# A change to a kernel

A Trainium2 kernel in raw Bass. Each change is traced through the code before it is run; then its result is given, and at the end why.

## The inputs

From the reference program:

~~~python
D_MODEL = 1024
BATCH = 1
SEQ = 512
DEPTH = 2
DEC_BATCH = 8
DEC_SEQ = 1
PAST_LEN = 2048
PAGE_SIZE = 128
N_MIXERS = 2
N_NSA_LAYERS = (DEPTH + 1) // 2
N_GLA_LAYERS = DEPTH // 2
NSA_HEADS = 16
NSA_HEAD_DIM = D_MODEL // NSA_HEADS
NSA_KV_HEADS = 4
NSA_GROUP = NSA_HEADS // NSA_KV_HEADS
NSA_Q_COLS = NSA_HEADS * NSA_HEAD_DIM
NSA_KV_COLS = 2 * NSA_KV_HEADS * NSA_HEAD_DIM
NSA_GATE_OFF = NSA_Q_COLS + 3 * NSA_KV_COLS
NSA_PROJ = NSA_GATE_OFF + 3 * NSA_HEADS
CMP_BLK = 64
SEL_BLK = 64
N_SEL = 16
WINDOW = 512
WIN_Q_BLK = 128
SEL_Q_BLK = 32
ATTN_SCALE = NSA_HEAD_DIM ** -0.5
ROPE_THETA = 10000.0
NEG_INF = -1e30
SEL_FORCE = 1e4
GLA_HEADS = 4
GLA_DK = D_MODEL // 2
GLA_DV = D_MODEL
GLA_DK_HEAD = GLA_DK // GLA_HEADS
GLA_DV_HEAD = GLA_DV // GLA_HEADS
GLA_RANK = 16
GLA_TAU = 16.0
GLA_CHUNK = 32
GLA_SCALE = GLA_DK_HEAD ** -0.5
GLA_PROJ = 2 * GLA_DK + 2 * GLA_DV + GLA_RANK
D_FF = -(-8 * D_MODEL // (3 * 256)) * 256
DN_ALPHA = (2.0 * DEPTH) ** 0.25
~~~

The reference program's inputs, by name, type and shape:

~~~text
x_prompt: float32 [1, 512, 1024]
x_sample: float32 [8, 1, 1024]
cache_cmp_kv: float32 [1, 160, 128, 2, 4, 64]
cache_slc_kv: float32 [1, 160, 128, 2, 4, 64]
cache_win_kv: float32 [1, 8, 512, 2, 4, 64]
state_gla: float32 [1, 8, 4, 128, 256]
page_table: int32 [8, 16]
nsa_w_in: float32 [1, 1024, 2608]
nsa_b_gate: float32 [1, 48]
nsa_pe_cmp: float32 [1, 64, 2, 64]
nsa_w_cmp1: float32 [1, 64, 2, 64, 64]
nsa_w_cmp2: float32 [1, 2, 64, 64]
nsa_w_out: float32 [1, 1024, 1024]
gla_w_in: float32 [1, 1024, 3088]
gla_w_gate2: float32 [1, 16, 512]
gla_b_gate2: float32 [1, 512]
gla_norm_g: float32 [1, 1024]
gla_w_out: float32 [1, 1024, 1024]
ffn_w_gu: float32 [2, 1024, 5632]
ffn_w_down: float32 [2, 2816, 1024]
ln_g: float32 [2, 2, 1024]
ln_b: float32 [2, 2, 1024]
~~~

## The kernel

This version passes the check below. Parts that the changes do not touch are left out, as marked.

~~~python
from collections import namedtuple
from contextlib import ExitStack
import numpy as np
import concourse.bass as bass
from concourse import mybir
ALU = mybir.AluOpType
ACT = mybir.ActivationFunctionType
AX = mybir.AxisListType
F32 = mybir.dt.float32
F32R = mybir.dt.float32r
I32 = mybir.dt.int32
BF16 = mybir.dt.bfloat16
# ... lines 13 to 16 left out
SEQ = 512
# ... lines 18 to 21 left out
ROWS = [P] * TILES + [NB]
# ... lines 23 to 28 left out
R = 4
# ... lines 30 to 43 left out
CH = 32
# ... lines 45 to 51 left out
QB, SUBP, DEPTH, SP_B, VB_SP = 4, 2, 3, 3, 8
class Chain:
    def __init__(self, eng, sem):
        self.eng, self.sem, self.n = eng, sem, 0
# ... lines 56 to 71 left out
ROW_UNIT = 32
ROW_SHARE = (0, 14, 20, ROW_UNIT)
def row_pages(eng, S, p, by):
    return [eng.value_load(S["pt"][0:1, p * ROW_UNIT + m:p * ROW_UNIT + m + 1], min_val=0, max_val=N_POOL - 1)
            for m in range(ROW_SHARE[by], ROW_SHARE[by + 1])]
def phase_project(nc, io, ps, xT, X, S, cst):
# ... lines 78 to 88 left out
    with ExitStack() as ctx:
        def sb(name, shape, dt=F32):
            return ctx.enter_context(nc.sbuf_tensor(name, shape, dt))
        def sem(name):
            return cst["sems"].new(name)
# ... lines 94 to 98 left out
        by_sin, by_cos = (nc.alloc_sbuf_tensor_at("by_" + n, [P, 2, NTOK], F32, offset=S["rows_at"] + (16 + 8 * i) * NTOK)
                          for i, n in enumerate(("sin", "cos")))
        LATE = -(-32 * NTOK // 1024)
        w1, pt = S["w1"], S["pt"]
# ... lines 103 to 130 left out
        def arrived(u):
# ... lines 132 to 138 left out
        def take_natural(copy, br, t, done):
            n = br * NT + t
            for a, dst in enumerate(natural(br)):
                ins = copy(dst[0:ROWS[t], t, :], ps[0:ROWS[t], 6 + n % 2, a * 256:a * 256 + 256])
            ins.then_inc(done, 1)
        def first_page(sp, m):
            page = sp.value_load(pt[0:1, m:m + 1], min_val=0, max_val=N_POOL - 1)
            sp.dma_start(S["rows0"][:, m].rearrange("p g d -> p (g d)"),
                         io["cache_cmp"][0].rearrange("n t a g d -> n t a (g d)")[bass.ds(page, 1), :, 0, :]
                         .rearrange("n t x -> (n t) x")).then_inc(cst["rows0_in"], 16)
        @block.sync
        def _(sp):
# ... lines 151 to 176 left out
            for br in range(3):
# ... lines 178 to 181 left out
                for a, src in enumerate(natural(br)):
# ... lines 183 to 189 left out
        def _(pool):
# ... lines 191 to 198 left out
            def x_low(n):
                t, hf = n // 2, n % 2
                pool.wait_ge(xh_done, n + 1)
                part = (slice(None), slice(4 * hf, 4 * hf + 4), slice(t * P, t * P + ROWS[t]))
                nc.gpsimd.tensor_tensor(X[1][part], xT[part], X[0][part].bitcast(F32), ALU.subtract).then_inc(xl_done, 1)
# ... lines 204 to 211 left out
            for u in range(NU):
                if u + SLOTS < NU:
                    take_low(u + SLOTS)
                if u in ROPED:
                    i = ROPED.index(u)
# ... lines 217 to 223 left out
        def _(pe):
# ... lines 225 to 256 left out
                        src = S["kT"][:, br, f, :] if br < 2 and f < 2 else kvT[:, f, :]
                        ins = nc.tensor.transpose(ps[0:ROWS[t], 6 + n % 2, f * P:(f + 1) * P],
                                                  src[:, t * P:t * P + ROWS[t]], cst["ident"][:])
                    ins.then_inc(nat_done, 1)
            for u in range(NU):
                pe.wait_ge(low_done, u + 1)
                if u >= 2:
                    pe.wait_ge(raw_done, u - 1)
                for hf in range(2):
                    if u == 0:
                        pe.wait_ge(xl_done, (FIRST, 2 * NT)[hf])
                    out = ps[:, 2 * (u % 2) + hf, 0:HALF]
                    c = slice(hf * HALF, (hf + 1) * HALF)
                    for k in range(KT):
                        nc.tensor.matmul(out, high[:, u % SLOTS, k, :], X[0][:, k, c], start=(k == 0), stop=False)
                        nc.tensor.matmul(out, high[:, u % SLOTS, k, :], X[1][:, k, c], start=False, stop=False)
                        ins = nc.tensor.matmul(out, low[:, u % SLOTS, k, :], X[0][:, k, c], start=False,
                                               stop=(k == KT - 1))
                ins.then_inc(proj_done, 1)
                if u - 1 in ROPED:
                    swap_halves(ROPED.index(u - 1))
                if u in NATURAL:
                    turn(NATURAL[u])
            pe.wait_ge(w_in[NU % RAWS], arrived(NU))
            pe.wait_ge(raw_done, NU - 1)
            for t in range(NT):
                for k in range(KT):
                    ins = nc.tensor.matmul(ps[0:ROWS[t], 0, t * 48:(t + 1) * 48], xT[:, k, t * P:t * P + ROWS[t]],
                                           raw[:, NU % RAWS, k, 0:48], start=(k == 0), stop=(k == KT - 1))
            ins.then_inc(gate_mm, 1)
            turn(2)
        @block.scalar
        def _(act):
            def round_high(u):
                if u >= SLOTS:
                    act.wait_ge(proj_done, u - SLOTS + 1)
                act.wait_ge(w_in[u % RAWS], arrived(u))
                nc.scalar.copy(high[:, u % SLOTS], raw[:, u % RAWS]).then_inc(high_done, 1)
            def naturals(br):
                for t in (1, 3):
                    act.wait_ge(nat_done, br * NT + t + 1)
                    take_natural(nc.scalar.copy, br, t, nat_act)
            for n in range(2 * NT):
                t, hf = n // 2, n % 2
                if n == FIRST:
                    round_high(0)
                act.wait_ge(xT_done, n + 1)
                part = (slice(None), slice(4 * hf, 4 * hf + 4), slice(t * P, t * P + ROWS[t]))
                nc.scalar.copy(X[0][part], xT[part]).then_inc(xh_done, 1)
            for u in range(1, SLOTS):
                round_high(u)
            for u in range(NU):
                if u in NATURAL:
                    naturals(NATURAL[u])
                act.wait_ge(proj_done, u + 1)
                b, f = (u - QT) // 4, (u - QT) % 4
                if b >= 1 and f < 2:
                    act.wait_ge(rope_done, QT + 2 * (b - 1) + f + 1)
                if b >= 1 and f >= 2:
                    act.wait_ge(nat_done, NT * b)
                nc.scalar.copy(halves(target(u)), ps[:, 2 * (u % 2):2 * (u % 2) + 2, 0:HALF]).then_inc(raw_done, 1)
                if u + SLOTS < NU:
# ... lines 319 to 328 stand in the diff
            nc.scalar.activation(S["gates"][:, 0:TILES, :], gpre[:, 0:TILES, :], ACT.Sigmoid).then_inc(gate_done, 1)
            nc.scalar.activation(S["gates"][0:NB, TILES, :], gpre[0:NB, TILES, :], ACT.Sigmoid).then_inc(gate_done, 1)
            naturals(2)
        @block.vector
        def _(dve):
            for n in range(2 * NT):
                t, hf = n // 2, n % 2
                dve.wait_ge(xtr_done, n + 1)
                src = ps[:, 4 + n % 4, :].rearrange("p (k t) -> p k t", k=4)[:, :, 0:ROWS[t]]
                nc.vector.tensor_copy(xT[:, hf * 4:hf * 4 + 4, t * P:t * P + ROWS[t]], src).then_inc(xT_done, 1)
            dve.wait_ge(tab_in, 48)
            def naturals(br):
                for t in (0, 2, 4):
                    dve.wait_ge(nat_done, br * NT + t + 1)
                    take_natural(nc.vector.tensor_copy, br, t, nat_dve)
            def rotate(i):
                dve.wait_ge(swap_done, i + 1)
                if i >= 2:
                    dve.wait_ge(rope_done, i - 1)
                nc.vector.tensor_tensor(halves(by_sin[:, i % 2]), ps[:, 4:6, 0:HALF], halves(rope[:, 1 if i < QT else 3]),
                                        ALU.mult).then_inc(sin_done, 1)
                dve.wait_ge(sin_done, i + 1)
                dve.wait_ge(cos_done, i + 1)
                nc.vector.tensor_tensor(roped(ROPED[i]), by_sin[:, i % 2], by_cos[:, i % 2], ALU.add).then_inc(rope_done, 1)
            for u in range(NU):
                if u - 1 in ROPED:
                    rotate(ROPED.index(u - 1))
                if u in NATURAL:
                    naturals(NATURAL[u])
            dve.wait_ge(gate_mm, 1)
            pg = ps[:, 0, 0:NT * 48].rearrange("p (t n) -> p t n", n=48)
            nc.vector.tensor_tensor(gpre[:, 0:TILES, :], pg[:, 0:TILES, :], bg[:].unsqueeze(1).to_broadcast([P, TILES, 48]),
                                    ALU.add).then_inc(gate_pre, 1)
            nc.vector.tensor_tensor(gpre[0:NB, TILES, :], pg[0:NB, TILES, :], bg[0:NB, :], ALU.add).then_inc(gate_pre, 1)
            naturals(2)
            dve.wait_ge(rope_done, len(ROPED))
            dve.wait_ge(raw_done, QT)
            dve.wait_ge(qz_zero, 1)
            for a in range(2):
                own = slice(64 * a, 64 * a + 64)
                q = S["qT"][own, :, SEQ:NTOK].rearrange("p (j r) b -> p j r b", j=2)
                for u in range(2):
                    dst = S["qs"][64 * u:64 * u + 64].rearrange("p b (j a r) -> p a j r b", j=2, a=2)[:, a]
                    for j in range(2):
                        nc.vector.tensor_copy(dst[:, j], q[:, j])
                for j in range(2):
                    h0 = 8 * j + 4 * a
                    nc.vector.tensor_copy(S["qz"][own, j, :, h0:h0 + 4].rearrange("p b r -> p r b"),
                                          S["qrT"][own, 4 * j:4 * j + 4, SEQ:NTOK])
            for br in range(2):
                nc.vector.tensor_copy(S["knew"][:, br], S["kT"][:, br, :, SEQ:NTOK])
def phase_compress(nc, io, ps, S, cst):
    QP, SHARE = ROW_UNIT, ROW_SHARE
    PARTS = NB * PAGES // QP
    EXTRA = TILES
    COLS = QP * G
    XC = EXTRA * G
    NALL = NB * PAGES * G + XC
# ... lines 387 to 394 stand in the diff
    def taken(n):
        return COLS + XC * (n in EX)
    with ExitStack() as ctx:
        def sb(name, shape, dt=F32):
            return ctx.enter_context(nc.sbuf_tensor(name, shape, dt))
        def sem(name):
            return cst["sems"].new(name)
        rows = (S["rows0"], sb("rows", [P, QP, G, D]))
        flat = [nc.alloc_sbuf_tensor_at("flat%d" % i, [P, 2, CD, WIDE], F32, offset=S["xT_at"] + 8 * CD * WIDE * i)
                for i in range(RING - 1)] + [sb("flat%d" % (RING - 1), [P, 2, CD, WIDE])]
        w1 = S["w1"]
        w2 = sb("w2", [P, D])
        hid = nc.alloc_sbuf_tensor_at("hid", [P, 2, NALL], F32, offset=cst["raw_at"])
        pe_bias = sb("pe_bias", [P, 2])
        pt = S["pt"]
        MAXC = COLS + XC
# ... lines 411 to 417 stand in the diff
        bias_done, ck_done, ckx_done = sem("bias_done"), sem("ck_done"), sem("ckx_done")
        kp = sb("kp", [P, 2, 32])
        sT = nc.alloc_sbuf_tensor_at("sT", [P, G, SEQ], F32, offset=S["naturals_at"])
        mx, sm = sb("mx_p", [P, NP4]), sb("sm_p", [P, NP4])
        sp_, vp = S["p_cmp"], S["vp"]
        vch = sem("p2_vchain")
        kp_zero, sT_done, sT_ready = sem("kp_zero"), sem("sT_done"), sem("sT_ready")
        ckx_ready, kp_ready, vp_done, vp_ready, s_done, s_taken, e_ready, e_done = (
            sem(n) for n in ("ckx_ready", "kp_ready", "vp_done", "vp_ready", "s_prompt", "s_taken", "shifted_prompt",
# ... lines 427 to 438 stand in the diff
            if n % 2 and n + 1 < len(UN):
                S["next_pages"][by] = row_pages(eng, S, (n + 1) // 2, by)
        def rows_there(eng, n):
# ... lines 442 to 453 stand in the diff
            if n in EX:
                for f in range(2):
                    src = S["cmpn"][:, 0:TILES, c * G * D:(c + 1) * G * D].rearrange("p t (g e) -> p e t g", g=G)
                    copy(dst[:, f, :, COLS:COLS + XC].rearrange("p e (t g) -> p e t g", g=G),
                         src[:, f * (D // 2) + CD * j:f * (D // 2) + CD * (j + 1)])
                copy(dst[:, :, :, PEC], S["pe_cmp"][:, c].rearrange("p (f e) -> p f e", f=2)[:, :, CD * j:CD * (j + 1)])
            src = rows[n % 2][:].rearrange("p s g (f e) -> p f e (s g)", f=2)
            copy(dst[:, :, :, 0:COLS], src[:, :, CD * j:CD * (j + 1), :]).then_inc(done, 1)
# ... lines 462 to 468 stand in the diff
                sp.dma_start(S[name][:], io[name + "_tab"]).then_inc(cst["att_tab"], 16)
            sp.wait_ge(cst["cmp_out"], 16 * 4)
# ... lines 471 to 477 stand in the diff
                c = UN[n][0]
                own = slice(64 * c, 64 * c + 64)
                act.wait_ge(pre_done, n + 1)
                if n >= 1:
# ... lines 482 to 505 stand in the diff
            sigmoid(len(UN) - 1)
        @block.vector
        def _(dve):
            ch = Chain(dve, vch)
            s4 = sp_[:].rearrange("p (t h) n -> p t h n", t=TILES)
            def new_keys():
                dve.wait_ge(ckx_done, 1)
                dve.wait_ge(kp_zero, 1)
                for c in range(2):
                    nc.vector.tensor_copy(S["ckT"][:, c, NALL - XC:NALL], ps[:, 6 + c, 0:XC]).then_inc(ckx_ready, 1)
                dve.wait_ge(ckx_ready, 2)
                for dup in range(2):
                    for hf in range(2):
                        src = S["ckT"][64 * hf:64 * hf + 64, 0, NALL - XC:NALL].rearrange("p (t j a) -> p a j t", j=2, a=2)[:, dup]
                        dst = kp[64 * dup:64 * dup + 64, :, 0:NPB].rearrange("p j (t u) -> p j t u", u=2)[:, :, :, hf]
                        nc.vector.tensor_copy(dst, src).then_inc(kp_ready, 1)
            def new_values():
                dve.wait_ge(vp_done, 1)
                nc.vector.tensor_copy(vp[:], ps[0:TILES * G, 7, P:2 * P]).then_inc(vp_ready, 1)
            def shift_scores():
                dve.wait_ge(pm_in, 16 * 2)
                dve.wait_ge(s_done, 1)
                for t in range(TILES):
                    src = ps[:, 4 + t, :].rearrange("p (h n) -> p h n", h=HEADS)[:, :, 0:NPB]
                    nc.vector.tensor_tensor(s4[:, t], src, S["pm_add"][:, t, :].unsqueeze(1).to_broadcast([P, HEADS, NPB]),
                                            ALU.add).then_inc(s_taken, 1)
                dve.wait_ge(s_taken, TILES)
                ch.step(nc.vector.tensor_reduce(mx[:], sp_[:], AX.X, ALU.max))
                nc.vector.tensor_tensor(sp_[:], sp_[:], mx[:].unsqueeze(2).to_broadcast([P, NP4, NPB]),
                                        ALU.subtract).then_inc(e_ready, 1)
            def prompt_softmax():
                dve.wait_ge(e_done, 1)
                for t in range(TILES):
                    ch.step(nc.vector.tensor_tensor(s4[:, t], s4[:, t],
                                                    S["pm_01"][:, t, :].unsqueeze(1).to_broadcast([P, HEADS, NPB]), ALU.mult))
                ch.step(nc.vector.tensor_reduce(sm[:], sp_[:], AX.X, ALU.add))
                ch.step(nc.vector.tensor_scalar(sm[:], sm[:], 1e-30, None, ALU.max))
                ch.step(nc.vector.reciprocal(sm[:], sm[:]))
                ch.step(nc.vector.tensor_tensor(sm[:].rearrange("p (t h) -> p t h", t=TILES),
                                                sm[:].rearrange("p (t h) -> p t h", t=TILES),
                                                S["gates"][:, 0:TILES, 0:HEADS], ALU.mult))
                ch.step(nc.vector.tensor_tensor(sp_[:], sp_[:], sm[:].unsqueeze(2).to_broadcast([P, NP4, NPB]), ALU.mult))
            def sides(n):
                c, p = UN[n]
                own, far = slice(64 * c, 64 * c + 64), slice(64 - 64 * c, 128 - 64 * c)
                bank = ps[:, 2 * (n % 2):2 * (n % 2) + 2, :]
                return own, far, bank
            def activate(n):
                c, p = UN[n]
                own, far, bank = sides(n)
                dve.wait_ge(chunk_done, CH * (n + 1))
                if n:
                    dve.wait_ge(pre_done, n)
                if p == 0:
                    nc.vector.tensor_copy(pe_bias[own, 1:2], bank[far, 0, PEC:PEC + 1]).then_inc(bias_done, 1)
                    dve.wait_ge(bias_done, 2 * c + 1)
                    nc.vector.tensor_tensor(pe_bias[own, 0:1], bank[own, 0, PEC:PEC + 1], pe_bias[own, 1:2],
                                            ALU.add).then_inc(bias_done, 1)
                nc.vector.tensor_copy(other[own, :, 0:taken(n)], bank[far, :, 0:taken(n)]).then_inc(other_done, 1)
                dve.wait_ge(other_done, n + 1)
                dve.wait_ge(bias_done, 2 * c + 2)
                if n:
                    dve.wait_ge(hid_done, n)
                nc.vector.scalar_tensor_tensor(out=pre[own, :, 0:taken(n)], in0=bank[own, :, 0:taken(n)], scalar=pe_bias[own, 0:1],
                                               in1=other[own, :, 0:taken(n)], op0=ALU.add, op1=ALU.add).then_inc(pre_done, 1)
            def finish(n):
                c, p = UN[n]
                own, far, bank = sides(n)
                dve.wait_ge(sig_done, n + 1)
                dve.wait_ge(pre_done, n + 1)
                if n in EX:
                    nc.vector.tensor_tensor(hid[own, :, NALL - XC:NALL], pre[own, :, COLS:COLS + XC], sig[own, :, COLS:COLS + XC],
                                            ALU.mult)
                nc.vector.tensor_tensor(hid[own, :, p * COLS:(p + 1) * COLS], pre[own, :, 0:COLS],
# ... lines 580 to 586 stand in the diff
                    if j == 3 and n:
                        finish(n - 1)
                    if j == 3 and n == 4:
                        new_values()
                if n == 3:
                    new_keys()
                if n == 5:
                    shift_scores()
                if n == 6:
                    prompt_softmax()
            activate(len(UN) - 1)
            finish(len(UN) - 1)
            for c in range(2):
                dve.wait_ge(ck_done, 1)
                nc.vector.tensor_copy(S["ckT"][:, c, 0:NALL - XC], ps[:, 4 + c, 0:NALL - XC])
        @block.tensor
        def _(pe):
            def new_blocks():
                pe.wait_ge(w2_in, 32)
                pe.wait_ge(hid_done, len(EX))
                for hf in range(2):
                    for c in range(2):
                        half = slice(64 * c, 64 * c + 64)
                        ins = nc.tensor.matmul(ps[64 * hf:64 * hf + 64, 6 + c, 0:XC], w2[half, :], hid[half, hf, NALL - XC:NALL],
                                               start=True, stop=True, tile_position=(64 * c, 64 * hf))
                ins.then_inc(ckx_done, 1)
            def prompt_values():
                pe.wait_ge(ckx_ready, 2)
                nc.tensor.transpose(ps[0:TILES * G, 7, P:2 * P], S["ckT"][:, 1, NALL - XC:NALL],
                                    cst["ident"][:]).then_inc(vp_done, 1)
            def prompt_scores():
                pe.wait_ge(kp_ready, 4)
                pe.wait_ge(vp_ready, 1)
                for j in range(2):
                    for r in range(R):
                        for u in range(2):
                            a = slice(64 * u, 64 * u + 64)
                            ins = nc.tensor.matmul(ps[32 * r:32 * r + 32, 4 + 2 * j + u, :], kp[a, j, :],
                                                   S["qT"][a, R * j + r, 0:SEQ], start=True, stop=True,
                                                   tile_position=(64 * u, 32 * r))
                    ins.then_inc(sT_done, 1)
            def turn_scores():
                pe.wait_ge(sT_ready, G)
                for t in range(TILES):
                    for g in range(G):
                        ins = nc.tensor.transpose(ps[:, 4 + t, g * P:(g + 1) * P], sT[:, g, t * P:(t + 1) * P], cst["ident"][:])
                ins.then_inc(s_done, 1)
            beside = {(3, 4): new_blocks, (4, 0): prompt_values, (4, 6): prompt_scores, (5, 2): turn_scores}
            for n, (c, p) in enumerate(UN):
                m = PEC + 1 if n in EX else COLS
                if p == 0:
                    pe.wait_ge(cst["w1_in"][c], 32)
                if n >= 2:
                    pe.wait_ge(pre_done, n - 1)
                for j in range(CH):
# ... lines 642 to 648 stand in the diff
                                half = slice(64 * hf, 64 * hf + 64)
                                ins = nc.tensor.matmul(ps[64 * far:64 * far + 64, 2 * (n % 2) + hf, 0:m],
                                                       w1[half, c, CD * j + e + D // 2 * far, :], flat[k % RING][half, far, e, 0:m],
                                                       start=(j == 0 and e == 0), stop=(j == CH - 1 and e == CD - 1),
                                                       tile_position=(64 * hf, 64 * far))
                    ins.then_inc(chunk_done, 1)
            pe.wait_ge(hid_done, len(UN))
            pe.wait_ge(s_taken, TILES)
            for hf in range(2):
                for c in range(2):
                    half = slice(64 * c, 64 * c + 64)
                    ins = nc.tensor.matmul(ps[64 * hf:64 * hf + 64, 4 + c, 0:NALL - XC], w2[half, :], hid[half, hf, 0:NALL - XC],
                                           start=True, stop=True, tile_position=(64 * c, 64 * hf))
            ins.then_inc(ck_done, 1)
def load_pages(eng, io, S, i, step, batches, arrived, free=None):
    kind, q, s = step
    a, slot = 0 if kind == "k" else 1, i % DEPTH
    pt, ring = S["pt"], S["ring"]
    pages = []
    if s < PAGES // SUBP:
        at = [(q * QB + b) * PAGES + s * SUBP + m for b in batches for m in range(SUBP)]
        pages = [eng.value_load(pt[0:1, x:x + 1], min_val=0, max_val=N_POOL - 1) for x in at]
    if free is not None:
        free(eng)
    cache = io["cache_slc"][0].rearrange("n t a g d -> n t a (g d)")
    wcache = io["cache_win"][0].rearrange("b (w p) a g d -> b p w a (g d)", p=P)
    for n, b in enumerate(batches):
        if s < PAGES // SUBP:
            for m in range(SUBP):
                eng.dma_start(ring[:, slot, b, m, :],
                              cache[bass.ds(pages[n * SUBP + m], 1), :, a, :].rearrange("n t x -> (n t) x"))\
                    .then_inc(arrived[slot], 16)
        else:
            w = (s - PAGES // SUBP) * SUBP
            eng.dma_start(ring[:, slot, b], wcache[q * QB + b, :, w:w + SUBP, a, :]).then_inc(arrived[slot], 32)
def diagonal_v(eng, S, heads, arrived):
    npb = SEQ // BLK
    for h in heads:
        for u in range(2):
            eng.dma_start(S["vb"][h * npb + u:(h + 1) * npb:2, h, :],
                          S["vp"][h // R:TILES * G:G, u * D:(u + 1) * D]).then_inc(arrived, 16)
def phase_cmp_attention(nc, io, ps, S, cst):
    NPB = SEQ // BLK
    COLS = NB * PAGES * G
    with ExitStack() as ctx:
        def sb(name, shape, dt=F32):
            return ctx.enter_context(nc.sbuf_tensor(name, shape, dt))
        def sem(name):
            return cst["sems"].new(name)
        vp, sp_, vb, pT = S["vp"], S["p_cmp"], S["vb"], S["pT"]
        ss = sb("ss", [P, 2, COLS])
        mxs, nmx, sms = sb("mxs", [P, 1]), sb("nmx", [P, 1]), sb("sms", [P, 1])
        psT = sb("psT", [P, 8, NB, 32])
        vn = sb("vn", [P, 4, P])
        imp = sb("imp", [NB * G, NBLK])
        gt = sb("gt", [NB * G, NBLK, NBLK])
        eq = sb("eq", [NB * G, NBLK, NBLK])
        rank = sb("rank", [NB * G, NBLK])
        sel = sb("sel", [NB * G, NBLK])
        vch, vb_zero = sem("p3_vchain0"), sem("vb_zero")
        pT_done, pT_ready = sem("pT_prompt"), sem("pT_in_sbuf")
# ... lines 710 to 813 left out
def phase_attention(nc, io, ps, X, S, cst, next_units):
# ... lines 815 to 829 left out
    TLAG, VLAG, EB = 4, 5, 4
# ... lines 831 to 837 left out
    for n in range(U + VLAG + 1):
        prompt.append(("qk", n, 0, 2.2 * width(n) / 1000 if n < U else 0.0))
        if TLAG <= n < U + TLAG:
            for f, part in enumerate(blocks(n - TLAG)):
                prompt.append(("turn", n - TLAG, f, 0.11 * len(part)))
# ... lines 843 to 883 left out
    FILL = {step: f for f, step in enumerate(x for x in ORDER if x[0] in ("turn", "keys", "probs", "back"))}
    LAST_SCORES = max(at for at, x in enumerate(ORDER) if x[0] == "scores")
    SWITCH = next(at for at, x in enumerate(ORDER) if at > LAST_SCORES and x[0] == "pv" and UN[x[1]][2] == 0)
    NEAR = {x[1] for at, x in enumerate(ORDER) if at < SWITCH and x[0] == "pv"}
# ... lines 888 to 890 left out
    SCORES_TO = {x: sum(y[0] == "scores" for y in ORDER[0:at]) for at, x in enumerate(ORDER) if x[0] == "pv"}
    PAIRS_TO = {x: sum(y[0] == "pv" and UN[y[1]][2] == 1 for y in ORDER[0:at])
                for at, x in enumerate(ORDER) if x[0] == "scores"}
    WHOLE_AT = {}
    for at, x in enumerate(ORDER):
# ... lines 896 to 904 left out
    with ExitStack() as ctx:
        def sb(name, shape, dt=F32):
            return ctx.enter_context(nc.sbuf_tensor(name, shape, dt))
        def sem(name):
            return cst["sems"].new(name)
# ... lines 910 to 923 left out
        pTs = [nc.alloc_sbuf_tensor_at("pTs%d" % q, [P, NPG, P], F32, offset=S[at])
               for q, at in enumerate(("qT_at", "naturals_at"))]
# ... lines 926 to 955 left out
        def load(eng, i, batches, arrived):
# ... lines 957 to 961 left out
            load_pages(eng, io, S, i, STEPS[i], batches, arrived, free)
# ... lines 963 to 973 left out
        def _(pool):
            def scale(n):
                w = width(n)
                pool.wait_ge(rg_ready, n + 1)
                part = e[n % EB][:, :, 0:w]
                nc.gpsimd.tensor_tensor(part, part, rg[:, n % 4].unsqueeze(2).to_broadcast([P, 2, w]), ALU.mult)\
# ... lines 980 to 986 left out
        def _(pe):
# ... lines 988 to 1005 left out
            def turn(n, f):
                pe.wait_ge(scaled, n + 1)
                b = fill(("turn", n, f))
                for x, (a, k) in enumerate(blocks(n)[f]):
# ... lines 1010 to 1140 left out
        def take(eng, copy, step):
# ... lines 1142 to 1144 left out
            if kind == "turn":
                if n >= 2:
                    eng.wait_ge(ppv_done, n - 1)
                part = blocks(n)[f]
                x = sum(len(b) for b in blocks(n)[0:f])
                ins = copy(pT[:, n % 2, x:x + len(part), :].rearrange("p k n -> p (k n)"), src[:, 0:len(part) * P])
# ... lines 1151 to 1194 left out
        def _(dve):
# ... lines 1196 to 1215 left out
            def out_low(n):
                p, t, _ = UN[n]
                dve.wait_ge(o_high, n // 2 + 1)
                part = (slice(None), p, slice(t * P, (t + 1) * P))
                dve.wait_ge(o_done, n // 2 + 1)
                nc.vector.scalar_tensor_tensor(out=X[1][part], in0=o_raw[:, n // 2 % 2], scalar=1.0,
                                               in1=X[0][part].bitcast(F32), op0=ALU.mult, op1=ALU.subtract)
# ... lines 1223 to 1264 left out
            def take_back(q):
                step = ("back", q, 0)
                dve.wait_ge(fill_done, FILL[step] + 1)
                for low in range(2):
                    for a in range(2):
                        src = ps[own(a), bank(step), 0:P].rearrange("p (b x) -> p b x", x=32)[:, :, 0:HEADS]
                        src = src.rearrange("p b (j a r) -> p a j r b", j=2, a=2)[:, a]
                        for j in range(2):
                            part = (own(a), slice(R * j, R * j + R), slice(SEQ + q * QB, SEQ + (q + 1) * QB))
                            if low:
                                ins = nc.vector.tensor_tensor(X[1][part], src[:, j], X[0][part].bitcast(F32), ALU.subtract)
                            else:
                                ins = nc.vector.tensor_copy(X[0][part], src[:, j])
# ... lines 1278 to 1316 left out
LAST_ROWS = tuple((t * P, t * P + n) for t, n in enumerate(ROWS))
LAST_ORDER = (0, 1, 3, 2, 4)
RANK = {t: n for n, t in enumerate(LAST_ORDER)}
RAW, RING, AHEAD, BEGUN, LOADED = 4, 8, 2, 4, 6
# ... lines 1321 to 1329 left out
class Walk:
    def __init__(self, stages, bounds, begun):
        self.units, self.passes, self.norms, self.first = [], [], [], []
        for s, (units, head, tail) in enumerate(stages):
# ... lines 1334 to 1347 left out
        self.end = {p: i for i, p in enumerate(self.passes)}
# ... lines 1349 to 1351 left out
        self.others = [i - g for i, g in enumerate(self.gates)]
        self.ups = [kinds[:i].count("up") for i in range(self.n + 1)]
    def cast_at(self, i):
        if i < 0:
            return range(min(RING, len(self.units)))
        u, hf = self.passes[i]
        return [u + RING] if hf == 1 and u + RING < len(self.units) else []
    def hidden_at(self, u, k, hf):
        stage = max(s for s, at in enumerate(self.first) if at <= u)
        return self.ups[self.end[(self.first[stage - 1] + 2 * k + 1, hf)]] + 1
    def norm_at(self, i, after):
        return [n for n, (_, _, e) in enumerate(self.norms) if min(e + after, self.n - 1) == i]
# ... lines 1364 to 1368 left out
def paired(t):
    return isinstance(t.W, tuple)
# ... lines 1371 to 1378 left out
def phase_trunk(nc, io, ps, cst, name, xT, X, H, stages, bounds, store, early=0, cast=0, begun=0, moved=None, then=None):
# ... lines 1380 to 1386 left out
    TURN = -NU % RING if then is not None else 0
    hidden_read = max(i for i, (u, _) in enumerate(passes) if units[u].src == "h")
    src = {"x": X, "h": H}
    bank0 = BANK0 if begun else 0
    with ExitStack() as ctx:
        def sb(n, shape, dt=F32):
            return ctx.enter_context(nc.sbuf_tensor(n + "_" + name, shape, dt))
        def sem(n):
            return cst["sems"].new(n + "_" + name)
        raw, w_in = cst["raw"], cst["w_in"][name]
        own = sb("w_own", [P, RING - AHEAD, 2, KT, P], F32R)
# ... lines 1398 to 1413 left out
        def arrived(u):
            return sum(64 if paired(units[v]) else 16 for v in range(u % RAW, u + 1, RAW))
        def high(u):
            s = (u + TURN) % RING
            return cst["w_high"][:, s] if s < AHEAD else (kept if s < BEGUN else own)[:, s - AHEAD, 0]
        def low(u):
            s = (u + TURN) % RING
# ... lines 1421 to 1426 left out
        def last_in(s):
            return max(u for u in range(NU) if (u + TURN) % RING == s)
# ... lines 1429 to 1460 left out
        def _(sp):
# ... lines 1462 to 1464 left out
            for u, t in enumerate(units):
# ... lines 1466 to 1510 left out
        def _(pe):
# ... lines 1512 to 1537 left out
            def turned_part(t, some):
                for k in some:
# ... lines 1540 to 1558 left out
            for n, (_, hf, e) in enumerate(norms):
# ... lines 1560 to 1563 left out
            for i, (u, hf) in enumerate(passes):
                t = units[u]
                for n, (_, _, e) in enumerate(norms):
# ... lines 1567 to 1597 left out
            for n, (_, _, e) in enumerate(norms):
# ... lines 1599 to 1605 left out
        def _(act):
            def round_high(u):
                k = units[u].kc
                if u >= RING:
                    made(act, walk.end[(u - RING, 1)])
                act.wait_ge(w_in[u % RAW], arrived(u))
# ... lines 1612 to 1694 left out
        def _(dve):
# ... lines 1696 to 1737 left out
            for i, (u, hf) in enumerate(passes):
# ... lines 1739 to 1797 left out
                for n in norm_at(i, 2):
                    w = width(norms[n][1])
                    dve.wait_ge(squared, 2 * n + 2)
                    for q, half in enumerate((4, 2, 1)):
# ... lines 1802 to 1824 left out
def phase_gla(nc, io, ps, xT, X, T, cst, r_units, next_units):
    NT = len(ROWS)
    NCH = SEQ // CH
    CPT = P // CH
# ... lines 1829 to 1834 left out
    BY_DVE = (1, 2, 3)
# ... lines 1836 to 1841 left out
    for b in range(NB):
# ... lines 1843 to 1848 left out
        if b in (0, 1, 3, 4, 6):
            ORDER.append(("pass", 8 + (0, 1, 3, 4, 6).index(b)))
# ... lines 1851 to 1886 left out
    with ExitStack() as ctx:
        def sb(name, shape, dt=F32):
            return ctx.enter_context(nc.sbuf_tensor("g_" + name, shape, dt))
        def sem(name):
            return cst["sems"].new("g_" + name)
# ... lines 1892 to 1954 left out
        def taken(eng, step, f=0):
            at, n = BANK[FILL[step] + f]
            eng.wait_ge(fill_out[at], n + 1)
        def evicted(eng, i):
            if i in BY_DVE:
                eng.wait_ge(r_dve, BY_DVE.index(i) + 1)
            else:
                eng.wait_ge(r_act, i + 1 - sum(j < i for j in BY_DVE))
# ... lines 1963 to 1967 left out
        def filled(eng, step, f=0):
# ... lines 1969 to 1976 left out
        def arrived(u):
# ... lines 1978 to 2046 left out
        def _(pe):
# ... lines 2048 to 2066 left out
            def low_rank():
                pe.wait_ge(cst["tabs_in"], 16)
                for f, c in enumerate((slice(0, SEQ), slice(SEQ, NTOK))):
# ... lines 2070 to 2126 left out
            def update(u):
# ... lines 2128 to 2134 left out
                for c in range(CPT):
                    if u:
                        pe.wait_ge(st_done, 8 * (u - 1) + 2 * (c + 1))
                    rr = slice(c * CH, (c + 1) * CH)
                    for s in range(2):
                        h = 2 * hp + s
                        ins = nc.tensor.matmul(ps[:, 2 + c, s * 256:(s + 1) * 256], ksn[rr, t, h, :],
                                               v[rr, t, h * 256:(h + 1) * 256], start=True, stop=True,
                                               tile_position=(c * CH, 0))
                    ins.then_inc(kv_done, 1)
            def output(t):
                taken(pe, ("att", t))
                pe.wait_ge(st_done, 8 * (2 * t + 2))
                for hp in range(2):
                    at = fill(("o", t), hp)
                    for s in range(2):
# ... lines 2151 to 2153 left out
                        for c in range(CPT):
                            j = t * CPT + c
                            if j:
                                ins = nc.tensor.matmul(ps[c * CH:(c + 1) * CH, at, dv], q[:, h, j * CH:(j + 1) * CH],
                                                       st[:, (j - 1) % SLOTS, h, :], start=False, stop=True,
                                                       tile_position=(0, c * CH), skip_group_check=True)
# ... lines 2160 to 2217 left out
        def _(act):
            ch = Chain(act, ach)
            def round_high(u):
                act.wait_ge(mm_done, 2 * (u - AHEAD) + 2)
                act.wait_ge(w_in[u % RAW], arrived(u))
                nc.scalar.copy(high[:, u % AHEAD], raw[:, u % RAW]).then_inc(high_done, 1)
            for step in ORDER:
                kind, n = step
                if kind == "pass":
                    u, hf = PASSES[n]
                    if n not in BY_DVE:
# ... lines 2229 to 2292 left out
                elif kind == "silu":
                    evicted(act, NP - 1)
                    evicted(act, BY_DVE[-1])
# ... lines 2296 to 2319 left out
        def _(dve):
# ... lines 2321 to 2339 left out
            for step in ORDER:
                kind, n = step
                if kind == "low":
                    for f, c in enumerate((slice(0, SEQ), slice(SEQ, NTOK))):
# ... lines 2344 to 2358 left out
                elif kind == "pass" and n in BY_DVE:
# ... lines 2360 to 2374 left out
                elif kind == "decay":
                    dve.wait_ge(lb_ready, 1)
                    l4 = lb[:].rearrange("p h (c n) -> p h c n", n=CH)
                    d4 = ks.rearrange("p h (c n) -> p h c n", n=CH)
                    nc.vector.tensor_tensor(d4, l4[:, :, :, CH - 1:CH].to_broadcast([P, GH, NCH, CH]), l4,
                                            ALU.subtract).then_inc(d_ready, 1)
                elif kind == "scale_q":
# ... lines 2382 to 2384 left out
                    nc.vector.tensor_copy(ends[:], ep[:].rearrange("p h (c n) -> p h c n", n=CH)[:, :, :, CH - 1])\
# ... lines 2386 to 2453 left out
def shape_tables():
# ... lines 2455 to 2472 left out
    return {"ropeT_tab": np.ascontiguousarray(rope), "swap_tab": swap.astype(f), "ident_tab": np.eye(P, dtype=f), "pm_01_tab": ok.astype(f),
# ... lines 2474 to 2476 left out
            "gla_mask_tab": ((q // CH == q.T // CH) & (q <= q.T)).astype(np.int32),
            "gla_reset_tab": np.broadcast_to(f(1) * (np.arange(SEQ) % CH != 0), (P, SEQ)).astype(f),
# ... lines 2479 to 2491 left out
def build(nc, io):
    with ExitStack() as top:
        def sb(name, shape, dt=F32):
            return top.enter_context(nc.sbuf_tensor(name, shape, dt))
        ps = top.enter_context(nc.psum_tensor("ps", [P, 8, 512], F32))
        cst = {"ident": sb("ident", [P, P]), "in": top.enter_context(nc.semaphore("consts_in")), "n": 16,
               "window_out": top.enter_context(nc.semaphore("window_out"))}
        cst["ps"] = ps
        for part in ("sp", "sw"):
            cst["pages_" + part] = [top.enter_context(nc.semaphore("pages_%s%d" % (part, i))) for i in range(DEPTH)]
        cst["w1_in"] = [top.enter_context(nc.semaphore("w1_in%d" % c)) for c in range(2)]
        for n in ("rows0_in", "cmp_out", "cmp_tab", "att_tab", "vb_in_sp", "vb_in_sw"):
# ... lines 2504 to 2509 left out
        S = {"next_pages": {}}
# ... lines 2511 to 2514 left out
        with nc.Block() as block, nc.sbuf_tensor("vec_rows", [VECS, P], F32) as rows, \
                nc.semaphore("vec_in") as vec_in, nc.semaphore("vec_tr") as vec_tr:
# ... lines 2517 to 2538 left out
        cst["pre_high"], cst["pre_low"] = ({n: top.enter_context(nc.semaphore("pre_%s_%s" % (part, n))) for n in ("g", "t1")}
                                           for part in ("high", "low"))
# ... lines 2541 to 2545 left out
        X = [x_parts[:, part] for part in range(2)] + [x_parts]
        Wo = io["nsa_w_out"][0].rearrange("(j a r d) n -> a d j r n", j=2, a=2, r=R)
        out_units = linear_units((Wo[0], Wo[1]), KT, "x", "res")
        with ExitStack() as nsa:
# ... lines 2550 to 2565 left out
            S["w1"] = nc.alloc_sbuf_tensor_at("w1", [P, 2, D, D], F32, offset=S["x_at"])
            S["pe_cmp"] = nc.alloc_sbuf_tensor_at("pe_cmp", [P, 2, D], F32, offset=S["x_at"] + 8 * D * D)
# ... lines 2568 to 2570 left out
            S["pt"] = nsa.enter_context(nc.sbuf_tensor("pt", [1, NB * PAGES], I32))
# ... lines 2572 to 2602 left out
        H = [h_parts[:, part] for part in range(2)] + [h_parts]
# ... lines 2604 to 2616 left out
        kept = [tuple(io[n][0, b].rearrange("t a g d -> (t a g d)")[at * G * D * 2:(at + WIN - 1) * G * D * 2]
# ... lines 2618 to 2632 left out
def kernel(**inputs):
# ... lines 2634 to 2636 left out
    arrays, io = {}, {}
# ... lines 2638 to 2641 left out
        io[name] = nc.dram_tensor("in_" + name, a.shape, mybir.dt.from_np(a.dtype), kind="ExternalInput").ap()
    for name, shape in _OUTS:
        io[name] = nc.dram_tensor("out_" + name, shape, F32, kind="ExternalOutput").ap()
    build(nc, io)
    r = _run(nc, [arrays], core_ids=[0])
    return tuple(r.results[0]["out_" + name] for name, _ in _OUTS)
~~~

## The check

Each version is built for the chip and then run in the instruction-level simulator with its race detector on. The run must end, and the outputs must be finite and agree with the reference within bounds. A version can fail by a data race, a semaphore race, a deadlock, NaN or inf, wrong values, a read of memory that it has not written, or a refusal by the build. The simulator fills memory that was never written with NaN and refuses most reads of bytes that still belong to an earlier tile.

## Change 1, to the kernel above

~~~diff
--- before.py
+++ after.py
@@ -319,10 +319,10 @@
                     round_high(u + SLOTS)
             for c in range(2):
                 for hf in range(2):
-                    act.dma_start(w1[64 * hf:64 * hf + 64, c], io["nsa_w_cmp1"][0, :, c]).then_inc(cst["w1_in"][c], 16)
+                    act.dma_start(S["pe_cmp"][64 * hf:64 * hf + 64, c], io["nsa_pe_cmp"][0, :, c, :]).then_inc(cst["rows0_in"], 16)
             for c in range(2):
                 for hf in range(2):
-                    act.dma_start(S["pe_cmp"][64 * hf:64 * hf + 64, c], io["nsa_pe_cmp"][0, :, c, :]).then_inc(cst["rows0_in"], 16)
+                    act.dma_start(w1[64 * hf:64 * hf + 64, c], io["nsa_w_cmp1"][0, :, c]).then_inc(cst["w1_in"][c], 16)
             act.wait_ge(pt_in, 16)
             S["next_pages"][1] = row_pages(act, S, 0, 1)
             act.wait_ge(gate_pre, 2)
@@ -387,8 +387,10 @@
     UN = [(c, p) for p in range(PARTS) for c in range(2)]
     EX = (0, 1)
     PEC = COLS + XC
-    CD, RING = 4, 4
+    CD, RING, LEFT = 4, 4, 2
     CH = D // 2 // CD
+    BY_ACT = (2, 6)
+    BY_DVE = tuple(j for j in range(CH) if j not in BY_ACT)
     WIDE = -(-(PEC + 1) // 4) * 4
     NP4 = TILES * HEADS
     NPB = SEQ // BLK
@@ -411,7 +413,8 @@
         other, pre, sig = (nc.alloc_sbuf_tensor_at("c_" + n, [P, 2, MAXC], F32,
                                                    offset=cst["raw_at"] + 8 * NALL + 8 * MAXC * i)
                            for i, n in enumerate(("other", "pre", "sig")))
-        rows_sp, rows_act, rows_sw = ([sem("rows_%s%d" % (n, s)) for s in range(2)] for n in ("sp", "act", "sw"))
+        most_rows, rest_of_rows = ([[sem("%s_rows_%s%d" % (some, n, s)) for s in range(2)] for n in ("sp", "act", "sw")]
+                                   for some in ("most", "rest_of"))
         w2_in, pm_in = sem("w2_in"), sem("pm_in")
         flat_act, flat_dve, chunk_done, other_done, pre_done, sig_done, hid_done = (
             sem(n) for n in ("flat_act", "flat_dve", "chunk_done", "other_done", "pre_done", "sig_done", "hid_done"))
@@ -427,12 +430,15 @@
                              "exp_prompt"))
         block = ctx.enter_context(nc.Block())
         cache = io["cache_cmp"][0].rearrange("n t a g d -> n t a (g d)")
-        def load_part(eng, n, by, arrived):
+        def load_part(eng, n, by):
             if n >= 2:
-                eng.wait_ge(flat_act, CH // 2 * (n - 1))
-                eng.wait_ge(flat_dve, CH // 2 * (n - 1))
+                eng.wait_ge(flat_act, len(BY_ACT) * (n - 1))
+                eng.wait_ge(flat_dve, len(BY_DVE) * (n - 1))
+                for part, there in enumerate(most_rows):
+                    eng.wait_ge(there[(n - 1) % 2], 16 * (SHARE[part + 1] - SHARE[part] - LEFT) * (n // 2))
             for m, page in zip(range(SHARE[by], SHARE[by + 1]), S["next_pages"][by]):
                 c = UN[n][0]
+                arrived = (most_rows if m < SHARE[by + 1] - LEFT else rest_of_rows)[by]
                 eng.dma_start(rows[n % 2][:, m].rearrange("p g d -> p (g d)"),
                               cache[bass.ds(page, 1), :, c, :].rearrange("n t x -> (n t) x"))\
                     .then_inc(arrived[n % 2], 16)
@@ -442,12 +448,13 @@
             if n == 0:
                 eng.wait_ge(cst["rows0_in"], 16 * (QP + 4))
                 return
-            for by, arrived in enumerate((rows_sp, rows_act, rows_sw)):
-                eng.wait_ge(arrived[n % 2], 16 * (SHARE[by + 1] - SHARE[by]) * (n // 2 + n % 2))
+            for by in range(3):
+                eng.wait_ge(most_rows[by][n % 2], 16 * (SHARE[by + 1] - SHARE[by] - LEFT) * (n // 2 + n % 2))
+                eng.wait_ge(rest_of_rows[by][n % 2], 16 * LEFT * (n // 2 + n % 2))
         def flatten(eng, copy, n, j, done):
             c, k = UN[n][0], CH * n + j
             dst = flat[k % RING]
-            if j < 2:
+            if j in (BY_ACT[0], BY_DVE[0]):
                 rows_there(eng, n)
             if k >= RING:
                 eng.wait_ge(chunk_done, k - RING + 1)
@@ -462,7 +469,7 @@
         @block.sync
         def _(sp):
             for n in range(1, len(UN)):
-                load_part(sp, n, 0, rows_sp)
+                load_part(sp, n, 0)
             for name in ("mask_s", "gsum", "expand", "tri"):
                 sp.dma_start(S[name][:], io[name + "_tab"]).then_inc(cst["cmp_tab"], 16)
             for name in ("gmask", "hot", "hmask"):
@@ -471,7 +478,7 @@
         @block.gpsimd
         def _(pool):
             for n in range(1, len(UN)):
-                load_part(pool, n, 2, rows_sw)
+                load_part(pool, n, 2)
         @block.scalar
         def _(act):
             def sigmoid(n):
@@ -482,24 +489,24 @@
                     act.wait_ge(hid_done, n)
                 nc.scalar.activation(sig[own, :, 0:taken(n)], pre[own, :, 0:taken(n)], ACT.Sigmoid).then_inc(sig_done, 1)
             for n in range(len(UN)):
-                for j in range(0, CH, 2):
+                for j in BY_ACT:
                     flatten(act, nc.scalar.copy, n, j, flat_act)
-                    if j == 2 and n:
+                    if j == BY_ACT[0] and n:
                         sigmoid(n - 1)
                 if n == 6:
                     act.wait_ge(e_ready, 1)
                     nc.scalar.activation(sp_[:], sp_[:], ACT.Exp, scale=SCALE).then_inc(e_done, 1)
                 if n == 0:
-                    load_part(act, 1, 1, rows_act)
+                    load_part(act, 1, 1)
                     for c in range(2):
                         act.dma_start(w2[64 * c:64 * c + 64], io["nsa_w_cmp2"][0, c]).then_inc(w2_in, 16)
                     for name in ("pm_add", "pm_01"):
                         act.dma_start(S[name][:], io[name + "_tab"]).then_inc(pm_in, 16)
                 if n + 2 < len(UN):
-                    load_part(act, n + 2, 1, rows_act)
+                    load_part(act, n + 2, 1)
                 if n == 4:
                     act.wait_ge(cst["cmp_out"], 16 * 4)
-                    act.wait_ge(flat_dve, CH // 2 * len(EX))
+                    act.wait_ge(flat_dve, len(BY_DVE) * len(EX))
                     for g in range(G):
                         act.wait_ge(sT_done, g // 2 + 1)
                         nc.scalar.copy(sT[:, g], ps[:, 4 + g, :]).then_inc(sT_ready, 1)
@@ -580,7 +587,7 @@
                                         sig[own, :, 0:COLS], ALU.mult).then_inc(hid_done, 1)
             nc.vector.memset(kp[:], 0.0).then_inc(kp_zero, 1)
             for n in range(len(UN)):
-                for j in range(1, CH, 2):
+                for j in BY_DVE:
                     flatten(dve, nc.vector.tensor_copy, n, j, flat_dve)
                     if j == 1 and n:
                         activate(n - 1)
@@ -642,7 +649,10 @@
                     k = CH * n + j
                     if (n, j) in beside:
                         beside[n, j]()
-                    pe.wait_ge(flat_dve if j % 2 else flat_act, k // 2 + 1)
+                    if j in BY_ACT:
+                        pe.wait_ge(flat_act, len(BY_ACT) * n + BY_ACT.index(j) + 1)
+                    else:
+                        pe.wait_ge(flat_dve, len(BY_DVE) * n + BY_DVE.index(j) + 1)
                     for e in range(CD):
                         for far in range(2):
                             for hf in range(2):
~~~

### Trace

1. Hunks in order.
- Projection, scalar engine: the `pe_cmp` loads (`rows0_in`) now precede the `w1` loads (`w1_in`).
- `phase_compress` constants: `LEFT = 2`, `BY_ACT = (2, 6)`, `BY_DVE` the other chunk indices.
- Semaphores: three row pairs become `most_rows` and `rest_of_rows`, three pairs each.
- `load_part`: new `flat_*` thresholds, a new wait on unit n-1's `most_rows`, and a choice of semaphore per page.
- `rows_there`: waits on both sets. `flatten`: calls it at j in (2, 0).
- SP and Pool calls lose an argument.
- Scalar loop over `BY_ACT`, sigmoid at j = 2, the `sT` guard uses `len(BY_DVE) * len(EX)`.
- Vector loop over `BY_DVE`. PE waits by list index.

2. DMA swap. Could `pe_cmp` at `S["x_at"] + 8 * D * D` land on X while PE reads it? The scalar loop has passed `act.wait_ge(proj_done, u + 1)` for every u, and the last projection matmul signals it. PE runs matmuls in order, so all X reads are over. The gate matmuls read `xT` and `raw`. `w1` takes 8·64·64 = 32768 bytes and `pe_cmp` starts right after, so the two are disjoint. `rows0_in` still gets four increments from here, and the wait stays 16·(32+4). Each `w1_in[c]` still gets 32.

3. Numbers. D = 64, so CH = 64/2/4 = 8. PARTS = 8·16/32 = 4, so `UN` has 8 units. BY_DVE = (0, 1, 3, 4, 5, 7): six vector and two scalar chunks per unit. `COLS` = 128, `XC` = 16.

4. Row semaphores. Shares are 14, 6 and 12. `m < SHARE[by + 1] - LEFT` gives SP m 0..11 (12 pages), ACT 14..17 (4), Pool 20..29 (10), with two left for each. `rows_there(1)` waits 192, 64 and 160, and 32 on each rest: one load. Unit 2 uses parity 0, which unit 0 never incremented: factor 1. Unit 3: factor 2, after units 1 and 3. Unit 7: factor 4, after 1, 3, 5, 7. Unit 6: factor 3, after 2, 4, 6. All exact.

5. The new wait in `load_part`: `there[(n - 1) % 2]` at factor n // 2. For n = 2 it is unit 1, factor 1; n = 3 unit 2, factor 1; n = 4 unit 3, factor 2; n = 7 unit 6, factor 3. Each equals the number of loads of that parity up to n-1.

6. Can different increments meet that wait? Unit n+1 shares the parity of n-1. Its load needs all flattening of unit n, whose `rows_there(n)` needs all three shares of unit n. An engine still waiting in `load_part(n)` has not issued its share, so unit n+1 increments cannot exist. For `rows_there(n)`, unit n+2 is issued only after both counts cover unit n, hence after both engines passed their waits. Each threshold needs every DMA's full 16, which the Trainium skill's DMA page gives as the only value meaning all data landed.

7. Does a load overwrite rows still being read? n = 2 waits `flat_act` 2 and `flat_dve` 6, all of unit 0. n = 7 waits 12 and 36, all of units 0..5. Closed.

8. Is each engine's first flatten of a unit guarded? ACT starts at j = 2, DVE at j = 0, and `if j in (BY_ACT[0], BY_DVE[0])` covers both. Unit 0 also has `rows0_in`, which covers `pe_cmp`.

9. Ring. Chunk k goes to slot k % 4, with CH a multiple of 4: j = 2 and 6 use slot 2 (ACT), the others slots 0, 1, 3 (DVE). Reuse waits `chunk_done` k-3; for k = 10 that is 7, and chunk 6 was the seventh. PE waits: (0,2) `flat_act` 1; (0,3) `flat_dve` 3; (4,6) `flat_act` 10; (7,7) `flat_dve` 48. Each is that chunk's own increment.

10. Could vector and PE lock? DVE at (n,1) has flattened everything of n-1 except ACT's chunks, and `activate(n-1)` waits 8n chunks. ACT's (n-1,6) needs only chunks through (n-1,2). ACT reaches it before `load_part(n+1)`. It then flattens (n,2), which needs `chunk_done` 8n-1, and `sigmoid(n-1)` waits for `pre_done`. DVE flattens (n,3) and waits `sig_done` in `finish`. All advance. j = 1 and j = 3, which hold the hooks, are still in BY_DVE.

11. Could ACT's blocking loads lock? At n = 0 it issues its share of unit 1 first, then waits in `load_part(2)` for `flat_dve` 6 and `most_rows` of unit 1; SP and Pool issue theirs unconditionally. Later, each engine's load of n-1 depends only on older units. ACT's share of n-1 was issued one iteration earlier. No cycle.

12. Middle hooks. PE (3,4) needs `hid_done` 2, from `finish(1)` at DVE (2,3). `new_keys` runs after DVE (3,7), whose ring wait is 28. PE (4,0) needs `ckx_ready` 2 from it, then `new_values` at DVE (4,3) follows `vp_done`. PE (4,6) needs `kp_ready` 4 and `vp_ready`. ACT at n = 4 first waits in `load_part(6)` for `flat_dve` 30; DVE (4,7) needs `chunk_done` 36, through (4,3), before PE's (4,6) hook. ACT then copies `sT`, releasing `turn_scores` at (5,2). `shift_scores` after DVE unit 5 precedes ACT's `e_ready` wait at unit 6. Closed.

13. Does `sT` overwrite `cmpn` while DVE reads it? `cmpn` is read in units 0 and 1, twelve vector chunks, and the guard is 6·2 = 12. ACT's own reads come earlier in its queue, and `sT_done` follows PE chunks that waited on `flat_act` for those units, so they had completed.

14. Leftovers. All old row names are replaced. The phase takes six more semaphores from `cst["sems"]`, whose code is left out, so the total cannot be formed. ACT copies and vector copies of fp32 SBUF are both legal. No SBUF tensor is added.

15. Weighing. The riskiest new access is the refill of `rows[n % 2]` with the added `most_rows` wait. It closes on `eng.wait_ge(flat_dve, len(BY_DVE) * (n - 1))` with its `flat_act` twin, and on step 6's chain. Only the unseen semaphore pool remains open. The forecast is a pass.

Verdict before the run: it passes the check (chance of passing: 90 in 100).

### Result

The version passed the check. It also gave the right result on a Trainium2 chip.

## Why change 1 passed

A near version failed with a semaphore race:

~~~text
SemaphoreRace: SP (I-2808) waits for semaphore $170 rows_sp1 >= 192, which can be met by SP (I-2586) (incremented it to 16), SP (I-2593) (incremented it to 32), SP (I-2600) (incremented it to 48), SP (I-2607) (incremented it to 64), SP (I-2614) (incremented it to 80), SP (I-2621) (incremented it to 96), SP (I-2628) (incremented it to 112), SP (I-2635) (incremented it to 128), SP (I-2642) (incremented it to 144), SP (I-2649) (incremented it to 160), SP (I-2656) (incremented it to 176), SP (I-2663) (incremented it to 192) and also by SP (I-2600) (incremented it to 48), SP (I-2607) (incremented it to 64), SP (I-2614) (incremented it to 80), SP (I-2621) (incremented it to 96), SP (I-2628) (incre [cut]
~~~

From that version to this one (the hunks that bear on the fault; 4 others are left out):

~~~diff
--- before.py
+++ after.py
@@ -388,5 +388,5 @@
     EX = (0, 1)
     PEC = COLS + XC
-    CD, RING = 4, 4
+    CD, RING, LEFT = 4, 4, 2
     CH = D // 2 // CD
     BY_ACT = (2, 6)
@@ -414,5 +414,6 @@
                                                    offset=cst["raw_at"] + 8 * NALL + 8 * MAXC * i)
                            for i, n in enumerate(("other", "pre", "sig")))
-        rows_sp, rows_act, rows_sw = ([sem("rows_%s%d" % (n, s)) for s in range(2)] for n in ("sp", "act", "sw"))
+        most_rows, rest_of_rows = ([[sem("%s_rows_%s%d" % (some, n, s)) for s in range(2)] for n in ("sp", "act", "sw")]
+                                   for some in ("most", "rest_of"))
         w2_in, pm_in = sem("w2_in"), sem("pm_in")
         flat_act, flat_dve, chunk_done, other_done, pre_done, sig_done, hid_done = (
@@ -430,12 +431,13 @@
         block = ctx.enter_context(nc.Block())
         cache = io["cache_cmp"][0].rearrange("n t a g d -> n t a (g d)")
-        def load_part(eng, n, by, arrived):
+        def load_part(eng, n, by):
             if n >= 2:
                 eng.wait_ge(flat_act, len(BY_ACT) * (n - 1))
                 eng.wait_ge(flat_dve, len(BY_DVE) * (n - 1))
-                for part, there in enumerate((rows_sp, rows_act, rows_sw)):
-                    eng.wait_ge(there[(n - 1) % 2], 16 * ((SHARE[part + 1] - SHARE[part]) * (n // 2) - 2))
+                for part, there in enumerate(most_rows):
+                    eng.wait_ge(there[(n - 1) % 2], 16 * (SHARE[part + 1] - SHARE[part] - LEFT) * (n // 2))
             for m, page in zip(range(SHARE[by], SHARE[by + 1]), S["next_pages"][by]):
                 c = UN[n][0]
+                arrived = (most_rows if m < SHARE[by + 1] - LEFT else rest_of_rows)[by]
                 eng.dma_start(rows[n % 2][:, m].rearrange("p g d -> p (g d)"),
                               cache[bass.ds(page, 1), :, c, :].rearrange("n t x -> (n t) x"))\
@@ -447,6 +449,7 @@
                 eng.wait_ge(cst["rows0_in"], 16 * (QP + 4))
                 return
-            for by, arrived in enumerate((rows_sp, rows_act, rows_sw)):
-                eng.wait_ge(arrived[n % 2], 16 * (SHARE[by + 1] - SHARE[by]) * (n // 2 + n % 2))
+            for by in range(3):
+                eng.wait_ge(most_rows[by][n % 2], 16 * (SHARE[by + 1] - SHARE[by] - LEFT) * (n // 2 + n % 2))
+                eng.wait_ge(rest_of_rows[by][n % 2], 16 * LEFT * (n // 2 + n % 2))
         def flatten(eng, copy, n, j, done):
             c, k = UN[n][0], CH * n + j
~~~

The place most easily broken is the extra wait in `load_part`, which asks for only part of unit n-1's pages. The near version put it on the shared `rows_*` semaphores with `16 * ((SHARE[part + 1] - SHARE[part]) * (n // 2) - 2)`. For SP at n = 2 that is 16·(14 - 2) = 192, while 14 DMAs add 16 each. Any twelve of the fourteen could reach it. The message shows this for `rows_sp1 >= 192`: one set runs from I-2586 to I-2663, another starts at I-2600.

The passing version sends the first 12 SP pages to their own semaphore through `arrived = (most_rows if m < SHARE[by + 1] - LEFT else rest_of_rows)[by]` and waits for 16·12·(n // 2). At n = 2 that is again 192, but now only those twelve DMAs can supply it. ACT has 4 such pages and Pool 10. `rows_there` waits for both sets, so the last two pages per engine still land before flattening. Unit n+1 cannot add early: `load_part(n + 1)` first waits for `most_rows` of unit n from all three engines, and each engine issues those loads only after its own waits in `load_part(n)`. The `flat_act` and `flat_dve` waits there reach only through unit n-1.

The rule, that a wait must not be reachable by different sets of increments, comes from the message. The DMA page agrees that only the full count shows all data landed.

The trace in hindsight. Steps 4 to 6 decided it: 12, 4 and 10 pages per load, thresholds equal to every increment issued for that parity up to unit n-1, and no unit n+1 increment while an engine waits in `load_part(n)`. Step 6 is false in one reason: the load of unit n+1 does not need the flattening of unit n. Its `flat_*` thresholds, `len(BY_ACT) * n` and `len(BY_DVE) * n`, cover units 0 to n-1 only. Its conclusion holds because `load_part(n + 1)` also waits for all three `most_rows` counts of unit n, and step 15 leans on the same chain. Step 3's sizes rest partly on left-out constants, and step 2's placement on left-out allocations. The pass settles step 14's open doubt about the `cst["sems"]` pool, and the chip run gave the right result. The trace did not name the mixed-semaphore alternative, but its count excludes it.

To carry over. When a wait is relaxed to cover only some of several DMAs in flight, check that its threshold equals everything that can have been added to that semaphore by then, apart from increments ordered after all those it counts; a count reachable by any twelve of fourteen names no particular transfers.
